# A change to a kernel

A Trainium2 kernel in raw Bass. Each change is traced through the code before it is run; then its result is given, and at the end why.

## The inputs

From the reference program:

~~~python
D_MODEL = 1024
BATCH = 1
SEQ = 1024
DEPTH = 2
DEC_BATCH = 8
DEC_SEQ = 4
PAST_LEN = 8192
PAGE_SIZE = 128
N_EVEN = (DEPTH + 1) // 2
N_ODD = DEPTH // 2
EPS = 1e-6
A_CH = 256
A_CONV = 31
B_HEAD_DIM = 64
B_HPG = 4
B_WINDOWS = (128, 512, 2048)
B_DILATIONS = (1, 4, 16)
B_GROUPS = 3
B_HEADS = B_GROUPS * B_HPG
B_SUB_WINDOW = 128
B_BLOCK = 128
N_BUCKETS = 32
MAX_DISTANCE = 2048
C_CH = 512
C_CONV = 3
D_CH = 512
D_GROUPS = 4
D_GROUP_CH = D_CH // D_GROUPS
D_CHUNK = 128
FFN_HIDDEN = -(-8 * D_MODEL // (3 * 256)) * 256
E_IN = 2 * A_CH + 3 * B_HEADS * B_HEAD_DIM
E_OUT_IN = A_CH + B_HPG * B_HEAD_DIM
O_IN = 3 * C_CH + 2 * D_CH
O_OUT_IN = C_CH + D_CH
kernel_name = "hybrid_confconv_dilattn_shortconv_gmlp_step"
~~~

The reference program's inputs, by name, type and shape:

~~~text
x_prompt: float32 [1, 1024, 1024]
x_sample: float32 [8, 4, 1024]
c_prompt: float32 [1, 1024]
c_sample: float32 [8, 1024]
state_a_conv: float32 [1, 8, 30, 256]
cache_b_kv0: float32 [1, 8, 128, 2, 4, 64]
cache_b_kv1: float32 [1, 8, 512, 2, 4, 64]
cache_b_kv2: float32 [1, 8, 2048, 2, 4, 64]
state_c_conv: float32 [1, 8, 2, 512]
rel_bias_table: float32 [32, 12]
ada_w: float32 [2, 1024, 6144]
ada_b: float32 [2, 6144]
norm_mix_g: float32 [2, 1024]
norm_ffn_g: float32 [2, 1024]
ffn_w_gate_up: float32 [2, 1024, 5632]
ffn_w_down: float32 [2, 2816, 1024]
final_norm_g: float32 [1024]
e_w_in: float32 [1, 1024, 2816]
a_conv_w: float32 [1, 31, 256]
a_conv_b: float32 [1, 256]
a_ln_g: float32 [1, 256]
a_ln_b: float32 [1, 256]
e_w_out: float32 [1, 512, 1024]
o_w_in: float32 [1, 1024, 2560]
c_conv_w: float32 [1, 3, 512]
c_conv_b: float32 [1, 512]
d_ln_g: float32 [1, 512]
d_ln_b: float32 [1, 512]
d_spatial_w: float32 [1, 4, 128, 128]
d_spatial_b: float32 [1, 4, 128]
o_w_out: float32 [1, 1024, 1024]
~~~

## The kernel

This version passes the check below. Parts that the changes do not touch are left out, as marked.

~~~python
from contextlib import ExitStack
from dataclasses import dataclass
import numpy as np
import concourse.bass as bass
from concourse import mybir
F32 = mybir.dt.float32
F32R = mybir.dt.float32r
ALU = mybir.AluOpType
ACT = mybir.ActivationFunctionType
AX_X = mybir.AxisListType.X
P = 128
D_MODEL = 1024
KT = D_MODEL // P
SEQ = 1024
NB, NS = 8, 4
S_TOK = NB * NS
TOK = SEQ + S_TOK
BLK = TOK // 3
LAST = SEQ - 2 * BLK
DILATIONS = (1, 4, 16)
WINDOWS = (128, 512, 2048)
HPG, DH = 4, 64
A_CH, A_CONV = 256, 31
C_CONV = 3
FFN = 2816
GROUPS = FFN // 256
N_BUCKETS, MAX_DISTANCE = 32, 2048
EPS = 1e-6
MASKED = -1e30
REL = 383
EXT_A = A_CONV - 1
EXT_C = C_CONV - 1
ADA_UNITS = 2 * 6 * D_MODEL // 256
V_ADA, V_MIX, V_FFN, V_FIN, V_AW, V_AB, V_ALG, V_ALB, V_CW, V_CB, V_DLG, V_DLB, V_ALL = (
    0, 96, 112, 128, 136, 198, 200, 202, 204, 216, 220, 224, 228)
def t5_bucket(dist):
    n = np.maximum(np.asarray(dist, dtype=np.int64), 0)
    exact = N_BUCKETS // 2
    large = exact + (np.log(np.maximum(n, 1) / exact) / np.log(MAX_DISTANCE / exact)
                     * (N_BUCKETS - exact)).astype(np.int32)
    return np.where(n < exact, n, np.minimum(large, N_BUCKETS - 1)).astype(np.int32)
def shape_constants():
    ident = np.eye(P, dtype=np.float32)
    rel = 255 - np.arange(REL)
    ok = (rel >= 0) & (rel <= P)
    prompt = np.zeros((N_BUCKETS + 1, 3, REL), np.float32)
    for g, d in enumerate(DILATIONS):
        prompt[t5_bucket(rel * d)[ok], g, np.nonzero(ok)[0]] = 1.0
        prompt[N_BUCKETS, g, ~ok] = MASKED
# ... lines 50 to 59 left out
    for g in (1, 2):
        dist = np.concatenate([(P - j) * DILATIONS[g], np.zeros(S_TOK, np.int64)])
        onehot[t5_bucket(dist), 3 + g, np.arange(160)] = 1.0
    mask[:, 0, :P] = np.where(j[None, :] >= row_s[:, None], 0.0, MASKED)
    mask[:, 0, P:] = np.where((col_b[None] == row_b[:, None]) & (col_s[None] <= row_s[:, None]), 0.0, MASKED)
    own = (col_b[None] == row_b[:, None]) & (col_s[None] == row_s[:, None])
    mask[:, 1:, P:] = np.where(own, 0.0, MASKED)[:, None]
    return {"ident": ident, "rel_prompt": prompt, "rel_sample": onehot, "mask_sample": mask, "row_step": steps,
            "pair_sum": np.tile(np.eye(S_TOK, 9, dtype=np.float32), (4, 1))}
@dataclass(eq=False)
class Item:
    kind: str
    raw: int = None
    unit: int = None
    big: int = None
    misc: int = None
    weights: str = ""
    col: int = 0
    role: str = ""
    layer: int = 0
    gate: int = 0
    src: str = ""
    slot: int = 0
    ready: int = 0
    first: int = None
    g: int = None
    i: int = 0
    j: int = None
    n: int = 0
    which: object = 0
    nt: int = 0
    taps: tuple = ()
    k: int = 0
    k_tiles: list = None
    vec: int = 0
    c: int = 0
# ... lines 96 to 98 left out
    x: int = 0
    v: int = 0
    new: int = 0
    qk: object = None
    tr: dict = None
    pv: object = None
    kt: int = 0
    rows: int = 0
    tp: int = 0
    tn: int = 0
    tok: int = 0
    out: int = 0
def key_tiles(g, sb):
    return 2 if (g == 0 and sb > 0) or (g == 1 and sb % 2 == 1) else 1
def make_plan():
    n = {"unit": 0, "big": 0, "misc": 0, "norm": 0}
    def take(what, count=1):
        n[what] += count
        return n[what] - count
    items = []
    ada_units, ada_open = [], []
    def ada_out():
        while ada_open:
            items.append(Item("ada_out", k=ada_open.pop().k, misc=take("misc")))
    def ada():
        ada_out()
        if len(ada_units) < ADA_UNITS:
            ada_units.append(Item("ada", k=len(ada_units), misc=take("misc")))
            ada_open.append(ada_units[-1])
            items.append(ada_units[-1])
    def dense(kind, weights, col, **kw):
        items.append(Item(kind, weights=weights, col=col, unit=take("unit"),
                          big=take("big", 2 if kind == "project" else 8), **kw))
    items.append(Item("setup", vec=take("misc"), c=take("misc"), ext=take("misc")))
# ... lines 133 to 137 left out
    def norm(layer, which):
        items.append(Item("norm", layer=layer, which=which, n=take("norm"), big=take("big")))
# ... lines 140 to 144 left out
    for g in range(3):
        for j, role in enumerate("qkv"):
            if g == 2 and role == "v":
                items.append(Item("ln_sum", which="a", nt=2))
            dense("project", "e_w_in", 2 + 3 * j + g, role=role, g=g)
            if tap < A_CONV and role != "v":
                last_tap = min(A_CONV, tap + (6 if role == "q" else 5))
                items.append(Item("conv", taps=(tap, last_tap)))
                tap = last_tap
        k_tiles = {0: [7], 1: [1, 3, 5, 7], 2: list(range(8))}[g]
        items.append(Item("tokens", g=g, v=take("misc", 8), new=take("misc"), k_tiles=k_tiles,
                          k=take("misc", len(k_tiles))))
        qk, tr, pv = {}, {}, {}
        for i in range(16 + 3):
# ... lines 159 to 171 left out
            if g == 2 and i == 12:
                items.append(Item("sample_load"))
    while len(ada_units) < ADA_UNITS:
        ada()
    ada_out()
    items.append(Item("x_back"))
    items.append(Item("sample", new=take("misc"), qk=take("big"), kt=take("misc", 8 * 5), rows=take("misc"),
                      tp=take("misc"), tn=take("misc"), pv=take("big")))
    dense("down", "e_w_out", 0, layer=0, gate=2, src="mid", slot=0, ready=1)
    items.append(Item("combine", big=take("big", 2)))
    dense("down", "e_w_out", 1, layer=0, gate=2, src="mid", slot=1, ready=2)
    items.append(Item("gate_sample", layer=0, gate=2))
    def ffn(layer):
        norm(layer, 1)
        as_made = n["norm"] - 1
        for g in range(GROUPS + 1):
            if g < GROUPS:
                dense("project", "ffn_w_gate_up", g, role="f_gate", layer=layer, j=g, **({"first": as_made} if g == 0 else {}))
                dense("project", "ffn_w_gate_up", GROUPS + g, role="f_up", layer=layer, j=g)
            if g >= 1:
                dense("down", "ffn_w_down", g - 1, layer=layer, gate=5, src="hidden", slot=(g - 1) % 2, j=g - 1)
        items.append(Item("gate_sample", layer=layer, gate=5))
    ffn(0)
# ... lines 195 to 202 left out
    for j in range(2):
        dense("project", "o_w_in", 8 + j, role="d_v", j=j)
    dense("down", "o_w_out", 0, layer=1, gate=2, src="mid", slot=0, ready=3)
    items.append(Item("ln_sum", which="d", nt=4))
    dense("down", "o_w_out", 1, layer=1, gate=2, src="mid", slot=1, ready=4)
    items.append(Item("ln_mean", which="d", nt=4, big=take("big")))
    dense("project", "o_w_in", 6, role="d_u", j=0)
    items.append(Item("d_load", misc=take("misc")))
    items.append(Item("ln_var", which="d", nt=4, big=take("big")))
    dense("project", "o_w_in", 7, role="d_u", j=1)
    items.append(Item("spatial", tok=take("misc", 9), big=take("big", 4)))
    for j in range(2):
        dense("down", "o_w_out", 2 + j, layer=1, gate=2, src="h", slot=j, ready=5 + j)
    items.append(Item("gate_sample", layer=1, gate=2))
    ffn(1)
    items.append(Item("final", n=take("norm"), big=take("big"), out=take("big", 9)))
    return items
def build_trunk(nc: bass.Bass, A: dict, O: dict):
    plan = make_plan()
    NRAW = 2
    def align(n):
        return (n + 31) // 32 * 32
    base = (nc.sbuf_base + 31) // 32 * 32
    top = [base]
    TILE4 = TOK * 4
    def region(nbytes):
        top[0] += nbytes
        return top[0] - nbytes
    R_X, R_HH, R_HL = region(KT * TILE4), region(KT * TILE4), region(KT * TILE4)
    R_MH, R_ML = region(4 * TILE4), region(4 * TILE4)
    R_W = region(6 * 8192)
    R_T = region(KT * TILE4 // 2)
    def at(name, off, shape, dt=F32):
        return nc.alloc_sbuf_tensor_at(name, shape, dt, offset=off)[:]
    small = [top[0]]
    def keep(name, shape, dt=F32):
        size = (int(np.prod(shape[1:])) * 4 + 31) // 32 * 32
        small[0] += size
        return at(name, small[0] - size, shape, dt)
    x = at("x", R_X, [P, KT, TOK])
    h_hi = at("h_hi", R_HH, [P, KT, TOK], F32R)
    h_lo = at("h_lo", R_HL, [P, KT, TOK], F32R)
    mid_hi = at("mid_hi", R_MH, [P, 2, 2, TOK], F32R)
    mid_lo = at("mid_lo", R_ML, [P, 2, 2, TOK], F32R)
    w_raw = [at(f"w_raw{s}", R_W + 8192 * s, [P, 2048]) for s in range(NRAW)]
    w_hi = [at(f"w_hi{s}", R_W + 8192 * (2 + s), [P, 2048], F32R) for s in range(2)]
    w_lo = [at(f"w_lo{s}", R_W + 8192 * (4 + s), [P, 2048], F32R) for s in range(2)]
    tmp = at("tmp", R_T, [P, 4, TOK])
    ident = keep("ident_sb", [P, P])
    mean_w = keep("mean_w", [P, P])
    pair_sum = keep("pair_sum_sb", [P, 9])
    vecs = keep("vecs", [P, V_ALL + 1])
    eps = vecs[:, V_ALL:V_ALL + 1]
    cs = keep("cs", [P, KT, S_TOK])
    small_cs = small[0] - 1024
    mod = keep("mod", [P, 12, KT, 9])
    acc_s = keep("acc_s", [P, KT, S_TOK])
    new_qk = keep("new_qk", [P, 512])
    q_new = at("q_new", small[0] - 2048, [P, 3, 2, S_TOK])
# ... lines 262 to 324 left out
    d_x = nc.dram_tensor("scratch_x", (P, KT * TOK), F32, kind="Internal").ap()
    d_rel = nc.dram_tensor("scratch_rel", (12, P * 384), F32, kind="Internal").ap()
    d_bias = nc.dram_tensor("scratch_bias_s", (P, 480), F32, kind="Internal").ap()
    d_o = nc.dram_tensor("scratch_o", (3, SEQ, 264), F32, kind="Internal").ap()
    d_kv = nc.dram_tensor("scratch_kv", (3, S_TOK, 512), F32, kind="Internal").ap()
    with ExitStack() as ctx:
        ps = ctx.enter_context(nc.psum_tensor("ps", [P, 8, 512], F32))
        def big(t):
            return ps[:, 3 * (t % 2):3 * (t % 2) + 3, :]
        def misc(q):
            return ps[:, 6 + q % 2, :]
        def sem(name):
            return ctx.enter_context(nc.semaphore(name))
        in_loaded, x_loaded, tabs_loaded = sem("in_loaded"), sem("x_loaded"), sem("tabs_loaded")
        raw_loaded = [sem(f"raw_loaded{s}") for s in range(NRAW)]
        w_hi_done, w_lo_done = sem("w_hi_done"), sem("w_lo_done")
        x_done = sem("x_done")
        big_ready, misc_ready = sem("big_ready"), sem("misc_ready")
# ... lines 343 to 372 left out
        def big_evacuated(e, t):
            e.wait_ge(big_free[t % 2], t // 2 + 1)
        def misc_evacuated(e, q):
            e.wait_ge(misc_free[q % 2], q // 2 + 1)
        def in_blocks(dst, tile, do):
            do(dst[:, 0:2 * BLK].rearrange("p (b n) -> p b n", b=2), tile[:, 0:2, 0:BLK])
            return do(dst[:, 2 * BLK:TOK], tile[:, 2, 0:BLK])
        def blocks(ap):
            return ap.rearrange("p (b n) -> p b n", b=3)
        unit_end = {}
        for it in plan:
            if it.kind in ("project", "down"):
                unit_end[it.unit] = (big_ready, it.big + (2 if it.kind == "project" else 8))
        attends = [it for it in plan if it.kind == "attend"]
        dense_items = [it for it in plan if it.kind in ("project", "down")]
        LO_DVE = (0, 2, 4, 6)
        def hi_made(e, n, k):
            e.wait_ge(nhi_act, 8 * n + k + 1)
        def lo_made(e, n, k):
            own = [j for j in range(KT) if (j in LO_DVE) == (k in LO_DVE)]
            e.wait_ge(h_dve if k in LO_DVE else h_pool, len(own) * n + own.index(k) + 1)
        squares_after = {}
        for i, it in enumerate(plan):
            if it.kind == "gate_sample":
                last = plan[i - 1]
                squares_after[last.big] = plan[i + 1].n
        def sq_tile(n, k):
            return tmp[:, 2, 0:SEQ] if k == 0 else tmp[:, 3, 0:SEQ] if k % 2 else (sq_first if n == 0 else tmp[:, 0, :])[:, 0:SEQ]
        ada_outs = [it for it in plan if it.kind == "ada_out"]
        x_tiles = [it.x for it in plan if it.kind == "x_in"]
        raw_of, raw_freed, raws = {}, [], 0
        for it in plan:
            if it.kind == "ada":
                it.raw, raws = raws, raws + 1
                raw_freed.append((misc_ready, it.misc + 1))
                continue
            u = {"rel": 0, "project": (it.unit or 0) + 1, "down": (it.unit or 0) + 1}.get(it.kind)
            if u in unit_end:
                raw_of[u], raws = raws, raws + 1
                raw_freed.append((w_lo_done, u + 1))
        ada_misc = {it.k: it.misc for it in plan if it.kind == "ada"}
        by_role = {(it.role, it.j or it.g or 0): it for it in dense_items if it.kind == "project" and it.role[0:2] != "f_"}
        K_STORES = (2, 4, 8)
        def hidden_done(it, m):
            return 2 * GROUPS * it.layer + 2 * it.j + m + 1
        def positions(g, ap):
            return ap.rearrange("p (r n) -> p r n", r=DILATIONS[g])
        def cache_cols(ap, g, a, b, s):
            v = ap.rearrange("p (h t) -> p h t", h=HPG)[:, 2 * a:2 * a + 2, :]
            return v[:, :, NS * b:NS * b + NS] if g == 0 else v[:, :, NS * b + s:NS * b + s + 1]
        CACHE_TILES = [(0, 0)] + [(1, s) for s in range(NS)] + [(2, s) for s in range(NS)]
        sample_item = next(it for it in plan if it.kind == "sample")
        state_item = next(it for it in plan if it.kind == "a_state")
        c_in_misc = {it.j: it.misc for it in plan if it.kind == "c_state_in"}
        c_conv_misc = {it.j: it.misc for it in plan if it.kind == "c_conv"}
        def o_stores(step):
            return 16 * sum(2 if n >= 32 else 1 for n in range(step % 4, step + 1, 4))
        block = ctx.enter_context(nc.Block())
        @block.sync
        def _(sp):
            def as_project(w):
                return w.rearrange("p (k n) -> p k n", k=KT)
            def as_down(w):
                return w.rearrange("p (k n) -> p k n", k=2)
            def load_raw(r, view, src):
                if r >= NRAW:
                    sp.wait_ge(*raw_freed[r - NRAW])
                sp.dma_start(view(w_raw[r % NRAW]), src).then_inc(raw_loaded[r % NRAW], 16)
            def columns(w, c):
                return w.rearrange("(k p) n -> p k n", p=P)[:, :, 256 * c:256 * c + 256]
            sp.dma_start(ident, A["ident"]).then_inc(in_loaded, 16)
            sp.dma_start(pair_sum, A["pair_sum"]).then_inc(in_loaded, 16)
            for part, names in enumerate((
                    ("ada_b",), ("norm_mix_g", "norm_ffn_g", "final_norm_g"),
                    ("a_conv_w", "a_conv_b", "a_ln_g", "a_ln_b", "c_conv_w", "c_conv_b", "d_ln_g", "d_ln_b"))):
                row = 0
                for name in names:
                    flat = A[name]
                    if len(flat.shape) == 2:
                        flat = flat.rearrange("a b -> (a b)")
                    elif len(flat.shape) == 3:
                        flat = flat.rearrange("a b c -> (a b c)")
                    k = flat.shape[0] // P
                    sp.dma_start(vrow[row:row + k, part, :], flat.rearrange("(r n) -> r n", n=P)).then_inc(in_loaded, 16)
                    row += k
            sp.dma_start(c_rows[0:1, :], A["c_prompt"]).then_inc(in_loaded, 16)
            sp.dma_start(c_rows[1:9, :], A["c_sample"]).then_inc(in_loaded, 16)
            v_last = by_role["v", 2]
            def load_cache(c):
                kv, b = divmod(c, NB)
                if c == 0:
                    sp.wait_ge(big_ready, v_last.big + 2)
                elif 3 <= c < NB + 3:
                    sp.wait_ge(misc_ready, sample_item.kt + 5 * (c - 3) + 5)
                elif c >= NB + 3:
                    sp.wait_ge(v_used, c - 3 - NB + 1)
                rows = [A[f"cache_b_kv{g}"][0, b, :, kv].rearrange("w h e -> w (h e)") for g in range(3)]
                sp.dma_start(cache[:, c % 3, 0, :], rows[0]).then_inc(cache_loaded[c % 3], 16)
                sp.dma_start(cache[:, c % 3, 1:5, :], rows[1].rearrange("(j s) e -> j s e", s=4))\
                    .then_inc(cache_loaded[c % 3], 16)
                sp.dma_start(cache[:, c % 3, 5:9, :], rows[2].rearrange("(j s) e -> j s e", s=16)[:, 0:NS, :])\
                    .then_inc(cache_loaded[c % 3], 16)
            dense_at = {it.unit: it for it in plan if it.unit is not None}
            def load_unit(u):
                it = dense_at.get(u)
                if it is None:
                    return
                w = A[it.weights][it.layer if it.weights[0:3] == "ffn" else 0]
                if it.kind == "project":
                    load_raw(raw_of[u], as_project, columns(w, it.col))
                else:
                    load_raw(raw_of[u], as_down, w[256 * it.col:256 * it.col + 256, :].rearrange("(k p) n -> p k n", p=P))
            after_v = 0
            for it in plan:
                if it.kind == "rel":
                    load_unit(0)
                elif it.kind == "ada":
                    if it.k == 1:
                        for n in range(8):
                            sp.dma_start(x_tok[:, n, :], A["x_prompt"][0, n * P:(n + 1) * P, :]).then_inc(x_loaded, 16)
                        sp.dma_start(xs_tok, A["x_sample"].rearrange("b s d -> (b s) d")).then_inc(x_loaded, 16)
                    after_v += raw_of.get(v_last.unit, raws) < it.raw
                    if after_v == 4:
                        for c in range(3):
                            load_cache(c)
                    layer, cb = divmod(it.k, 24)
                    load_raw(it.raw, as_project, columns(A["ada_w"][layer], cb))
                elif it.kind in ("project", "down"):
                    load_unit(it.unit + 1)
                elif it.kind == "sample":
                    for c in range(3, 2 * NB):
                        load_cache(c)
            fin = plan[-1]
            for n in range(9):
                big_evacuated(sp, fin.out + n)
                if n < 8:
                    sp.dma_start(O["y_prompt"][0, n * P:(n + 1) * P, :], y_rows[:, n, :]).then_inc(y_stored, 16)
                else:
                    sp.dma_start(O["y_sample"].rearrange("b s d -> (b s) d"), y_rows[0:S_TOK, n, :])\
                        .then_inc(y_stored, 16)
            sp.wait_ge(y_stored, 16 * 9)
            sp.wait_ge(st_stored, 16 * 2)
            sp.wait_ge(kv_stored, 16 * 6)
            sp.wait_ge(k_stored, 16 * K_STORES[2])
            sp.wait_ge(cst_stored, 16 * 4)
            sp.wait_ge(vd_stored, 16)
            sp.wait_ge(caches_moved, 16 * 3 * NB)
            sp.wait_ge(x_stored, 16)
            sp.wait_ge(rel_stored, 32)
            for s in range(4):
                sp.wait_ge(o_stored[s], o_stores(47 - 3 + s))
        @block.scalar
        def _(act):
            def split_hi(u):
                r = raw_of[u]
                act.wait_ge(raw_loaded[r % NRAW], 16 * (r // NRAW + 1))
                if u >= 2:
                    act.wait_ge(*unit_end[u - 2])
                act.activation(w_hi[u % 2], w_raw[r % NRAW], ACT.Copy).then_inc(w_hi_done, 1)
            def evacuate(t, func, dst, **kw):
                act.wait_ge(big_ready, t + 1)
                return act.activation(blocks(dst), big(t)[:, :, 0:BLK], func, **kw).then_inc(big_free[t % 2], 1)
            def square(n, k):
                if k >= 3:
                    act.wait_ge(sq_summed, 8 * n + k - 2)
                act.activation(sq_tile(n, k), x[:, k, 0:SEQ], ACT.Square).then_inc(sq_made, 1)
            def squares(t0):
                if t0 in squares_after:
                    for m in range(KT):
                        big_evacuated(act, t0 + m)
                        square(squares_after[t0], m)
            for it in plan:
# ... lines 545 to 549 left out
                elif it.kind == "ada":
                    if it.k == 8:
                        act.wait_ge(x_stored, 16)
                    act.wait_ge(misc_ready, it.misc + 1)
                    act.activation(ada_rows[it.k >= 8], misc(it.misc)[:, 0:256], ACT.Copy)\
                        .then_inc(misc_free[it.misc % 2], 1)
                elif it.kind == "x_in":
                    if it.k % 2:
                        act.wait_ge(big_ready, it.x + 1)
                        act.activation(x[:, it.k, 0:SEQ].rearrange("p (b n) -> p b n", b=2), big(it.x)[:, 0:2, :], ACT.Copy)
                        act.activation(x[:, it.k, SEQ:TOK], big(it.x)[:, 2, 0:S_TOK], ACT.Copy)\
                            .then_inc(big_free[it.x % 2], 1)
                    big_evacuated(act, it.x)
                    square(0, it.k)
                elif it.kind in ("norm", "final"):
# ... lines 565 to 568 left out
                    for k in range(KT if it.kind == "norm" else 0):
# ... lines 570 to 576 left out
                        else:
                            act.activation(nt[:, k, 0:SEQ], nt[:, k, 0:SEQ], ACT.Identity, bias=shift).then_inc(aff_made, 1)
                            act.wait_ge(aff_made, 4 * n + k // 2 + 1)
                            act.activation(h_hi[:, k, 0:SEQ], nt[:, k, 0:SEQ], ACT.Copy).then_inc(nhi_act, 1)
                        if k == 0:
                            act.wait_ge(affs_made, n + 1)
                            act.activation(h_hi[:, :, SEQ:TOK], nt[:, :, SEQ:TOK], ACT.Copy).then_inc(xs_hi, 1)
                    if it.kind == "final":
                        for m in range(1, 9, 2):
# ... lines 586 to 589 left out
                elif it.kind == "project":
                    if it.unit + 1 in unit_end:
                        split_hi(it.unit + 1)
                    for m in range(2):
# ... lines 594 to 600 left out
                        elif it.role == "f_up":
                            big_evacuated(act, t)
                            act.activation(mid_hi[:, it.j % 2, m, :], tmp[:, m, :], ACT.Copy).then_inc(hid_hi, 1)
                        elif it.role == "q":
                            d, g = DILATIONS[it.g], it.g
# ... lines 606 to 628 left out
                        elif it.role == "c_out":
                            big_evacuated(act, t)
                            act.activation(mid_hi[:, it.j, m, :], tmp[:, m, :], ACT.Copy).then_inc(mixed_hi, 1)
                elif it.kind == "down":
                    if it.unit + 1 in unit_end:
                        split_hi(it.unit + 1)
                    squares(it.big)
                elif it.kind == "a_state":
                    for m, (n, w) in enumerate(((EXT_A, 256), (120, 512))):
                        act.wait_ge(misc_ready, it.misc + m + 1)
                        act.activation(st_out[0:n, m:m + w // 256, :].rearrange("p a n -> p (a n)"),
                                       misc(it.misc + m)[0:n, 0:w], ACT.Copy).then_inc(misc_free[(it.misc + m) % 2], 1)
                    misc_evacuated(act, it.misc)
                    act.dma_start(O["a_conv_prompt"][0, 0], st_out[0:EXT_A, 0, :]).then_inc(st_stored, 16)
# ... lines 643 to 645 left out
                elif it.kind == "tokens":
# ... lines 647 to 649 left out
                    for n in range(len(it.k_tiles)):
                        q = it.k + n
                        act.wait_ge(misc_ready, q + 1)
                        act.activation(k_rows[:, n, :], misc(q)[:, 0:256], ACT.Copy).then_inc(misc_free[q % 2], 1)
                    for q in (it.v + 6, it.v + 7, it.new, it.k + len(it.k_tiles) - 1, it.k + max(0, len(it.k_tiles) - 2)):
                        misc_evacuated(act, q)
# ... lines 656 to 667 left out
                    W = WINDOWS[g]
# ... lines 669 to 716 left out
                elif it.kind == "ln_var":
# ... lines 718 to 722 left out
                    for m in range(it.nt):
                        act.wait_ge(ln_scaled, 2 if it.which == "a" else first + m + 1)
                        G, B = (V_ALG, V_ALB) if it.which == "a" else (V_DLG, V_DLB)
                        if it.which == "a":
                            act.activation(s if m == 0 else q, v[:, m, :], ACT.Silu, bias=vecs[:, B + m:B + m + 1],
                                           scale=vecs[:, G + m:G + m + 1]).then_inc(ln_out, 1)
                            act.wait_ge(ln_out, m + 1)
                            act.activation(mid_hi[:, 0, m, :], s if m == 0 else q, ACT.Copy).then_inc(mixed_hi, 1)
                        else:
                            act.activation(v[:, m, :], v[:, m, :], ACT.Identity, bias=vecs[:, B + m:B + m + 1],
                                           scale=vecs[:, G + m:G + m + 1]).then_inc(ln_out, 1)
                elif it.kind == "sample":
                    for n in range(1, 40, 2):
                        q = it.kt + n
                        act.wait_ge(misc_ready, q + 1)
                        w = P * (2 if n % 5 == 4 else 4)
                        act.activation(kTs[:, n % 2, 0:w], misc(q)[:, 0:w], ACT.Copy).then_inc(misc_free[q % 2], 1)
                    act.wait_ge(s_max, 1)
                    act.activation(p_s, p_s, ACT.Exp, bias=den_s[:, 0:1], accum_out=den_s[:, 1:2]).then_inc(s_exp, 1)
# ... lines 742 to 746 left out
                elif it.kind == "combine":
                    for a in range(2):
# ... lines 749 to 751 left out
                        if a == 0:
                            big_evacuated(act, sample_item.pv)
                        act.activation(mid_hi[:, 1, a, SEQ:TOK], att_s[:, a, :], ACT.Copy).then_inc(mixed_hi, 1)
                elif it.kind == "c_conv":
                    if it.j:
# ... lines 757 to 767 left out
                elif it.kind == "spatial":
                    for n in range(1, 8, 2):
                        q = it.tok + n
                        act.wait_ge(misc_ready, q + 1)
                        act.activation(vd_tok[:, n, :], misc(q), ACT.Copy).then_inc(misc_free[q % 2], 1)
                    misc_evacuated(act, it.tok + 8)
                    act.dma_start(O["d_v_sample"][0].rearrange("b s c -> (b s) c"), vd_new).then_inc(vd_stored, 16)
                    for g in range(4):
                        act.wait_ge(yd_made, g + 1)
                        act.activation(h_hi[:, g, :], ln_t[:, g % 2, :], ACT.Copy).then_inc(mixed_hi, 1)
        @block.vector
        def _(dve):
            link = [0]
            def own(ins):
                link[0] += 1
                ins.then_inc(dve_link, 1)
                dve.wait_ge(dve_link, link[0])
            ln_adds, x_dones = [0], [0]
            def add_square(n, k):
                if k >= 1:
                    dve.wait_ge(sq_made, 8 * n + k + 1)
                    if k >= 2:
                        dve.wait_ge(sq_summed, 8 * n + k - 1)
                    dve.tensor_tensor(tmp[:, 2, 0:SEQ], tmp[:, 2, 0:SEQ], sq_tile(n, k), ALU.add).then_inc(sq_summed, 1)
            def evacuate_down(t0, layer, gate):
                for m in range(KT):
                    t, g = t0 + m, mod[:, 6 * layer + gate, m, 0:1]
                    dve.wait_ge(big_ready, t + 1)
                    for dst, src in ((x[:, m, 0:2 * BLK].rearrange("p (b n) -> p b n", b=2), big(t)[:, 0:2, 0:BLK]),
                                     (x[:, m, 2 * BLK:SEQ], big(t)[:, 2, 0:LAST])):
                        dve.scalar_tensor_tensor(dst, src, g, dst, ALU.mult, ALU.add)
                    dve.tensor_tensor(acc_s[:, m, :], big(t)[:, 2, LAST:BLK], acc_s[:, m, :], ALU.add)\
                        .then_inc(big_free[t % 2], 1)
                    if t0 in squares_after and m >= 1:
                        add_square(squares_after[t0], m - 1)
            def low(dst, hi, src):
                return dve.tensor_tensor(dst, src, hi.bitcast(F32), ALU.subtract)
            for it in plan:
# ... lines 806 to 853 left out
                elif it.kind in ("norm", "final"):
# ... lines 855 to 874 left out
                    def scaled(k):
                        dve.scalar_tensor_tensor(nt[:, k, 0:SEQ], x[:, k, 0:SEQ], mod[:, c, k, 0:1], rs[:, 0:SEQ],
                                                 ALU.mult, ALU.mult).then_inc(xn_made, 1)
# ... lines 878 to 894 left out
                    for k in range(KT + 1):
                        if k + 2 < KT:
                            scaled(k + 2)
                        if k - 1 in LO_DVE:
                            hi_made(dve, n, k - 1)
                            dve.scalar_tensor_tensor(h_lo[:, k - 1, 0:SEQ], nt[:, k - 1, 0:SEQ], mod[:, c - 1, k - 1, 0:1],
                                                     h_hi[:, k - 1, 0:SEQ].bitcast(F32), ALU.add, ALU.subtract).then_inc(h_dve, 1)
                elif it.kind == "project":
                    for m in range(2):
# ... lines 904 to 907 left out
                        T = big(t)
# ... lines 909 to 957 left out
                elif it.kind in ("conv", "c_conv"):
# ... lines 959 to 973 left out
                    for k in taps:
                        for m in range(2):
                            w = vecs[:, w0 + width * k + col + m:w0 + width * k + col + m + 1]
                            for sample in range(2):
# ... lines 978 to 983 left out
                                else:
                                    dve.wait_ge(done, before - 4 + 2 * m + sample + 1)
                                    ins = dve.scalar_tensor_tensor(dst, src, w, dst, ALU.mult, ALU.add)
                                ins.then_inc(done, 1)
# ... lines 988 to 1078 left out
                elif it.kind == "sample":
# ... lines 1080 to 1103 left out
                    own(dve.reciprocal(den_s[:, 2:3], den_s[:, 1:2]))
                    dve.tensor_scalar(p_s, p_s, den_s[:, 2:3], None, ALU.mult).then_inc(s_norm, 1)
                    dve.wait_ge(misc_ready, it.tn + 1)
                    dve.tensor_copy(pT_n.rearrange("p g r -> p (g r)"), misc(it.tn)[0:S_TOK, 0:384])\
                        .then_inc(misc_free[it.tn % 2], 1)
                    rows = nat.rearrange("p g n a c -> p g (n a) c")
                    C = comb
# ... lines 1111 to 1126 left out
                    O_ = [rows[:, g, :, 0:128].rearrange("p n (h d) -> p n h d", h=2) for g in range(3)]
# ... lines 1128 to 1167 left out
                    def mixed(g):
                        t, y = it.big + g, ln_t[:, g % 2, :]
                        dve.wait_ge(big_ready, t + 1)
                        dve.tensor_tensor(y[:, 0:SEQ].rearrange("p (n i) -> p n i", i=P),
                                          big(t)[:, 0:2, :].rearrange("p b (n i) -> p (b n) i", i=P),
                                          bs_b[:, g, :].unsqueeze(1).to_broadcast([P, 8, P]), ALU.add)
                        dve.tensor_tensor(y[:, SEQ:TOK].rearrange("p (b s) -> p b s", b=NB),
                                          big(t)[:, 2, 0:S_TOK].rearrange("p (b s) -> p b s", b=NB),
                                          bs_b[:, g, 0:NS].unsqueeze(1).to_broadcast([P, NB, NS]), ALU.add)\
                            .then_inc(big_free[t % 2], 1)
                        big_evacuated(dve, t)
                        dve.tensor_tensor(y, y, u_fm[:, g, :], ALU.mult).then_inc(yd_made, 1)
                    def mixed_lo(g):
                        dve.wait_ge(mixed_hi, 8 + g + 1)
                        dve.wait_ge(yd_made, g + 1)
                        ins = low(h_lo[:, g, :], h_hi[:, g, :], ln_t[:, g % 2, :])
                        if g % 2:
                            ins.then_inc(mixed_ready, 1)
                        else:
                            own(ins)
# ... lines 1188 to 1197 left out
                        mixed_lo(g - 1)
                    mixed_lo(3)
        @block.gpsimd
        def _(pool):
            link = [0]
            def own(ins):
                link[0] += 1
                ins.then_inc(pool_link, 1)
                pool.wait_ge(pool_link, link[0])
            splits = [0]
            def split_lo(u):
                pool.wait_ge(w_hi_done, u + 1)
                pool.tensor_tensor(w_lo[u % 2], w_raw[raw_of[u] % NRAW], w_hi[u % 2].bitcast(F32), ALU.subtract)\
                    .then_inc(w_lo_done, 1)
                splits[0] = u + 1
            def splits_done():
                pool.wait_ge(w_lo_done, splits[0])
            def move_caches(b):
                for g in range(3):
                    W = WINDOWS[g]
                    src = A[f"cache_b_kv{g}"][0, b, NS:W].rearrange("w k h e -> (w k h e)")
                    dst = O[f"kv{g}_sample"][0, b, 0:W - NS].rearrange("w k h e -> (w k h e)")
                    pool.dma_start(dst.rearrange("(n c) -> n c", c=2048), src.rearrange("(n c) -> n c", c=2048))\
                        .then_inc(caches_moved, 16)
            moved = [0]
            for it in plan:
                if it.kind == "setup":
                    pool.dma_start(tab, A["rel_bias_table"]).then_inc(tabs_loaded, 16)
# ... lines 1226 to 1316 left out
        def _(pe):
            def big_slot(t):
                if t >= 2:
                    pe.wait_ge(big_free[t % 2], t // 2)
            def misc_slot(q):
                if q >= 2:
                    pe.wait_ge(misc_free[q % 2], q // 2)
            def dense_tile(t, K, w, x_hi, x_lo):
                big_slot(t)
                for k in range(K):
                    for n, (wt, xt) in enumerate(((w(w_hi_s, k), x_hi), (w(w_hi_s, k), x_lo), (w(w_lo_s, k), x_hi))):
                        for b in range(3):
                            mm = pe.matmul(big(t)[:, b, 0:BLK], wt, xt[:, k, b * BLK:b * BLK + BLK],
                                           start=(k == 0 and n == 0), stop=(k == K - 1 and n == 2))
                mm.then_inc(big_ready, 1)
            w_hi_s, w_lo_s = 0, 1
            def project(u, t):
                pe.wait_ge(w_lo_done, u + 1)
                halves = [w[u % 2].rearrange("p (k n) -> p k n", k=KT) for w in (w_hi, w_lo)]
                for m in range(2):
                    dense_tile(t + m, KT, lambda s, k: halves[s][:, k, m * P:m * P + P], h_hi, h_lo)
            def project_as_made(u, t, n):
                pe.wait_ge(w_lo_done, u + 1)
                halves = [w[u % 2].rearrange("p (k n) -> p k n", k=KT) for w in (w_hi, w_lo)]
                for m in range(2):
                    big_slot(t + m)
                for k in range(KT):
                    hi_made(pe, n, k)
                    if k == 0:
                        pe.wait_ge(xs_hi, n + 1)
                    for step, (s, xt) in enumerate(((0, h_hi), (1, h_hi), (0, h_lo))):
                        if step == 2:
                            lo_made(pe, n, k)
                            if k == 0:
                                pe.wait_ge(xs_lo, n + 1)
                        for m in range(2):
                            for b in range(3):
                                mm = pe.matmul(big(t + m)[:, b, 0:BLK], halves[s][:, k, m * P:m * P + P],
                                               xt[:, k, b * BLK:b * BLK + BLK],
                                               start=(k == 0 and step == 0), stop=(k == KT - 1 and step == 2))
                            if k == KT - 1 and step == 2:
                                mm.then_inc(big_ready, 1)
            def down(u, t, x_hi, x_lo):
                pe.wait_ge(w_lo_done, u + 1)
                halves = [w[u % 2].rearrange("p (k n) -> p k n", k=2) for w in (w_hi, w_lo)]
                for m in range(KT):
                    dense_tile(t + m, 2, lambda s, k: halves[s][:, k, m * P:m * P + P], x_hi, x_lo)
            def mean(t, src):
                big_slot(t)
                for b in range(3):
                    mm = pe.matmul(big(t)[:, b, 0:BLK], mean_w, src[:, b * BLK:b * BLK + BLK], start=True, stop=True)
                mm.then_inc(big_ready, 1)
            for it in plan:
                if it.kind == "setup":
                    pe.wait_ge(in_loaded, 16 * 16)
                    pe.wait_ge(consts_made, 1)
                    col = 0
                    for part, n in enumerate((V_MIX, V_AW - V_MIX, V_ALL - V_AW)):
                        mm = pe.transpose(misc(it.vec)[:, col:col + n], vrow[0:n, part, :], ident[0:n, 0:n])
                        col += n
# ... lines 1377 to 1403 left out
                            .then_inc(misc_ready, 1)
                    for n in range(2):
                        q = it.rels + n
                        misc_slot(q)
                        for s in range(3):
                            mm = pe.matmul(misc(q)[:, 160 * s:160 * s + 160],
                                           tab_s[:, max(0, 3 * n + s - 3)].rearrange("k h t -> k (h t)"),
                                           oh_s[:, 3 * n + s, :], start=True, stop=True)
                        mm.then_inc(misc_ready, 1)
                elif it.kind == "ada":
                    if it.k == 0:
                        misc_evacuated(pe, next(i.c for i in plan if i.kind == "setup"))
                    pe.wait_ge(raw_loaded[it.raw % NRAW], 16 * (it.raw // NRAW + 1))
                    misc_slot(it.misc)
                    w = w_raw[it.raw % NRAW].rearrange("p (k n) -> p k n", k=KT)
                    for k in range(KT):
                        j = S_TOK * (k % 4)
                        mm = pe.matmul(misc(it.misc)[j:j + S_TOK, 0:256], cs[:, k, :], w[:, k, :],
                                       start=(k < 4), stop=(k >= 4), skip_group_check=True)
                    mm.then_inc(misc_ready, 1)
                elif it.kind == "ada_out":
                    misc_evacuated(pe, ada_misc[it.k])
                    misc_slot(it.misc)
                    for m in range(2):
                        mm = pe.matmul(misc(it.misc)[:, 9 * m:9 * m + 9], ada_rows[it.k >= 8][:, m * P:m * P + P], pair_sum,
                                       start=True, stop=True)
                    mm.then_inc(misc_ready, 1)
# ... lines 1431 to 1443 left out
                elif it.kind == "project":
                    if it.first is None:
                        project(it.unit, it.big)
                    else:
                        project_as_made(it.unit, it.big, it.first)
                elif it.kind == "down":
                    if it.src == "hidden":
# ... lines 1451 to 1453 left out
                    if it.src in ("mid", "hidden"):
                        down(it.unit, it.big, mid_hi[:, it.slot], mid_lo[:, it.slot])
                    else:
                        down(it.unit, it.big, h_hi[:, 2 * it.slot:2 * it.slot + 2, :], h_lo[:, 2 * it.slot:2 * it.slot + 2, :])
                elif it.kind == "a_state":
                    for s in range(2):
# ... lines 1460 to 1652 left out
_OUTS = [("y_prompt", (1, 1024, 1024)), ("y_sample", (8, 4, 1024)), ("a_conv_prompt", (1, 1, 30, 256)),
# ... lines 1654 to 1657 left out
def kernel(**inputs):
# ... lines 1659 to 1662 left out
    for name, a in {**inputs, **shape_constants()}.items():
        a = np.ascontiguousarray(a)
        arrays[f"in_{name}"] = a
        A[name] = nc.dram_tensor(f"in_{name}", a.shape, mybir.dt.from_np(a.dtype), kind="ExternalInput").ap()
    for name, shape in _OUTS:
        O[name] = nc.dram_tensor(f"out_{name}", shape, F32, kind="ExternalOutput").ap()
# ... lines 1669 to 1672 left out
~~~

## The check

Each version is built for the chip and then run in the instruction-level simulator with its race detector on. The run must end, and the outputs must be finite and agree with the reference within bounds. A version can fail by a data race, a semaphore race, a deadlock, NaN or inf, wrong values, a read of memory that it has not written, or a refusal by the build. The simulator fills memory that was never written with NaN and refuses most reads of bytes that still belong to an earlier tile. The race detector takes semaphore waits and drains, with what follows from them, as order. Queue order serves between TensorE's matmuls and transposes, except in the row-tile case below; on another engine it does not order a compute instruction's write after an earlier compute instruction's read, whatever the distance. It also counts as data races, when nothing orders them, two engines on one PSUM bank and 32-partition quadrant, reads included; two matmuls from different row tiles of one tiling mode into one bank and quadrant; and two Pool instructions in which different Q7 cores both read or both write the same 16 partitions, the cores being counted from each operand's start partition. A wait on an engine's compute instruction covers its earlier compute instructions. Most reads of SBUF or PSUM bytes last written under another tensor's name are refused, padding included.

## Change 1, to the kernel above

~~~diff
--- before.py
+++ after.py
@@ -219,7 +219,7 @@
     return items
 def build_trunk(nc: bass.Bass, A: dict, O: dict):
     plan = make_plan()
-    NRAW = 2
+    NRAW = 3
     def align(n):
         return (n + 31) // 32 * 32
     base = (nc.sbuf_base + 31) // 32 * 32
@@ -230,7 +230,7 @@
         return top[0] - nbytes
     R_X, R_HH, R_HL = region(KT * TILE4), region(KT * TILE4), region(KT * TILE4)
     R_MH, R_ML = region(4 * TILE4), region(4 * TILE4)
-    R_W = region(6 * 8192)
+    R_W = region((NRAW + 2) * 8192)
     R_T = region(KT * TILE4 // 2)
     def at(name, off, shape, dt=F32):
         return nc.alloc_sbuf_tensor_at(name, shape, dt, offset=off)[:]
@@ -245,8 +245,8 @@
     mid_hi = at("mid_hi", R_MH, [P, 2, 2, TOK], F32R)
     mid_lo = at("mid_lo", R_ML, [P, 2, 2, TOK], F32R)
     w_raw = [at(f"w_raw{s}", R_W + 8192 * s, [P, 2048]) for s in range(NRAW)]
-    w_hi = [at(f"w_hi{s}", R_W + 8192 * (2 + s), [P, 2048], F32R) for s in range(2)]
-    w_lo = [at(f"w_lo{s}", R_W + 8192 * (4 + s), [P, 2048], F32R) for s in range(2)]
+    w_lo = [at(f"w_lo{s}", R_W + 8192 * s, [P, 2048], F32R) for s in range(NRAW)]
+    w_hi = [at(f"w_hi{s}", R_W + 8192 * (NRAW + s), [P, 2048], F32R) for s in range(2)]
     tmp = at("tmp", R_T, [P, 4, TOK])
     ident = keep("ident_sb", [P, P])
     mean_w = keep("mean_w", [P, P])
@@ -409,7 +409,7 @@
             u = {"rel": 0, "project": (it.unit or 0) + 1, "down": (it.unit or 0) + 1}.get(it.kind)
             if u in unit_end:
                 raw_of[u], raws = raws, raws + 1
-                raw_freed.append((w_lo_done, u + 1))
+                raw_freed.append(unit_end[u])
         ada_misc = {it.k: it.misc for it in plan if it.kind == "ada"}
         by_role = {(it.role, it.j or it.g or 0): it for it in dense_items if it.kind == "project" and it.role[0:2] != "f_"}
         K_STORES = (2, 4, 8)
@@ -1207,7 +1207,7 @@
             splits = [0]
             def split_lo(u):
                 pool.wait_ge(w_hi_done, u + 1)
-                pool.tensor_tensor(w_lo[u % 2], w_raw[raw_of[u] % NRAW], w_hi[u % 2].bitcast(F32), ALU.subtract)\
+                pool.tensor_tensor(w_lo[raw_of[u] % NRAW], w_raw[raw_of[u] % NRAW], w_hi[u % 2].bitcast(F32), ALU.subtract)\
                     .then_inc(w_lo_done, 1)
                 splits[0] = u + 1
             def splits_done():
@@ -1332,12 +1332,12 @@
             w_hi_s, w_lo_s = 0, 1
             def project(u, t):
                 pe.wait_ge(w_lo_done, u + 1)
-                halves = [w[u % 2].rearrange("p (k n) -> p k n", k=KT) for w in (w_hi, w_lo)]
+                halves = [w.rearrange("p (k n) -> p k n", k=KT) for w in (w_hi[u % 2], w_lo[raw_of[u] % NRAW])]
                 for m in range(2):
                     dense_tile(t + m, KT, lambda s, k: halves[s][:, k, m * P:m * P + P], h_hi, h_lo)
             def project_as_made(u, t, n):
                 pe.wait_ge(w_lo_done, u + 1)
-                halves = [w[u % 2].rearrange("p (k n) -> p k n", k=KT) for w in (w_hi, w_lo)]
+                halves = [w.rearrange("p (k n) -> p k n", k=KT) for w in (w_hi[u % 2], w_lo[raw_of[u] % NRAW])]
                 for m in range(2):
                     big_slot(t + m)
                 for k in range(KT):
@@ -1358,7 +1358,7 @@
                                 mm.then_inc(big_ready, 1)
             def down(u, t, x_hi, x_lo):
                 pe.wait_ge(w_lo_done, u + 1)
-                halves = [w[u % 2].rearrange("p (k n) -> p k n", k=2) for w in (w_hi, w_lo)]
+                halves = [w.rearrange("p (k n) -> p k n", k=2) for w in (w_hi[u % 2], w_lo[raw_of[u] % NRAW])]
                 for m in range(KT):
                     dense_tile(t + m, 2, lambda s, k: halves[s][:, k, m * P:m * P + P], x_hi, x_lo)
             def mean(t, src):
~~~

### Trace

1. The hunks, in order.
 - `NRAW = 3`: the raw ring goes from 2 to 3 slots, so `raw_loaded` becomes three semaphores and every `r % NRAW` and `r - NRAW` changes.
 - `R_W = region((NRAW + 2) * 8192)`: 5 slots of 8192 bytes instead of 6.
 - `w_lo` gets NRAW slots at `R_W + 8192 * s`, the addresses of `w_raw`; `w_hi` moves to slots 3 and 4.
 - `raw_freed.append(unit_end[u])`: the wait before a slot is reloaded changes from `w_lo_done` to `big_ready`.
 - `split_lo` writes `w_lo[raw_of[u] % NRAW]`.
 - `project`, `project_as_made` and `down` read `w_lo` at the same index.

2. Layout. `w_raw` and `w_lo` share bytes 0 to 24575 of `R_W`, and `w_hi` takes 24576 to 40959, so 5 * 8192 = 40960 bytes hold everything. The region shrinks by 8192 bytes, so these printed regions need no more space. Lines 262 to 324 are left out, so other overlays on `R_W` cannot be judged.

3. Is the subtraction legal in place? Output and first input are the same 2048 four-byte elements per partition, in the same order, in SBUF, on GpSimd. Each Q7 core serves its own 16 partitions of every operand, as the Trainium skill's GPSIMD reference states, so no core reads another's output. An element is read before its own result is written to the same place. This holds.

4. Names and readers. The DMA writes under `w_raw`. `split_hi` and the ada matmul read `w_raw`; `split_lo` reads it and writes `w_lo`; the PE then reads `w_lo`.
 Does ACT still read `w_raw` while Pool overwrites it? `pool.wait_ge(w_hi_done, u + 1)` waits for that activation to complete. Does the PE read too early? `pe.wait_ge(w_lo_done, u + 1)` closes that. A later load writes the bytes under `w_raw` again before any `w_raw` read. Naming and order hold.

5. `w_hi` reuse is still by `u % 2`, guarded by `act.wait_ge(*unit_end[u - 2])`. The `raw_loaded` targets `16 * (r // NRAW + 1)` in ACT and PE follow NRAW. For r = 0, 1, 2 the target is 16 on three different semaphores; for r = 3 it is 32 on the first. A second load into a slot is issued only after its previous user's release, so increments of two loads on one semaphore do not mix.

6. Is the new release late enough? With `w_lo` in the raw slot, the slot is in use until the unit's last matmul. `unit_end[u]` is `big_ready` at `it.big + 2` for a project and `it.big + 8` for a down, the completion of that unit's last tile. As data protection it is right. Whether it can always be reached is a separate question.

7. Run the ring for dense units in a row. At item u, SP issues the load of u + 1 as raw r. With no ada between, raw r - 3 belongs to unit u - 2, whose end needs no later load. For example, in `ffn` the load of unit u + 1 waits for the end of u - 2 while u - 1 and u are already loaded. This advances.

8. Now the ring with ada items between. The numbering loop gives unit u + 1 its raw at item u, before any ada that follows item u. Let v be `v_last` (g = 2, role "v"), and let r0 be the raw of the next unit, the first `down` on `e_w_out`. Any ada after item v gets r0+1, r0+2, r0+3 and so on. How many such ada items precede that down? Lines 159 to 171 are left out, so the exact places inside the attend loop are unknown.

9. A lower bound follows from printed lines. SP counts `after_v += raw_of.get(v_last.unit, raws) < it.raw` and loads caches 0 to 2 only at `after_v == 4`; the sample loop starts at `range(3, 2 * NB)`. Those caches must be loaded for the passing kernel, so at least four ada items have a raw above that of v.
 The raw of v is taken at the preceding dense item, g = 2 role "k". Between that item and item v the printed body appends only a possible `conv` and the `ln_sum`, no ada. So all of those four or more come after item v.
 They also precede the down, because `while len(ada_units) < ADA_UNITS: ada()` makes all 48 units before `x_back`, `sample` and `dense("down", "e_w_out", 0, ...)`.

10. Trips after item v.
 - Down unit: raw r0, loaded at item v.
 - First ada: r0+1, waits on `raw_freed[r0 - 2]`.
 - Second ada: r0+2, waits on `raw_freed[r0 - 1]`.
 - Third ada: r0+3, waits on `raw_freed[r0]`, which is now `(big_ready, down.big + 8)`.
 `load_raw` does that wait on SP itself, so SP stops there and issues nothing after it.

11. Can `big_ready` reach that value? The third ada on the PE executes `pe.wait_ge(raw_loaded[it.raw % NRAW], 16 * (it.raw // NRAW + 1))`, which only the blocked load can satisfy. The down stands later in the PE's stream, since the PE walks the same `plan` in order. Its eight tiles supply the counts `down.big + 1` to `down.big + 8`. So the PE waits for SP's load, and SP's load waits for the PE's later matmuls.

12. Does the old condition break the cycle in the passing code? There the entry for r0 was `(w_lo_done, u + 1)`, met by Pool once ACT had split the loaded weights. `split_hi(it.unit + 1)` stands at item v on ACT, ahead of the ada items, so no matmul of the down was needed. The change of release introduces the cycle, and a third slot only puts it off by one ada. An earlier similar stop after `rel` depends on lines left out and is not needed.

13. Weighing. The in-place subtraction and the names hold, and no race appears in the printed accesses. The circular wait between SP's load r0+3 and the PE's ada is certain on every schedule unless an unseen place stops first in the same way. Forecast: the run deadlocks.

Verdict before the run: it deadlocks (chance of passing: 3 in 100).

### Result

The version deadlocked.

~~~text
DeadlockException: Deadlock detected!
simulate(): machine quiescent with 27 timeline(s) still parked — deadlock:
  core 0 I-192: parked on SemWait { wait: SyncWait { sync_type: semaphore, id: 109, ant_name: Some("big_ready"), wait_mode: sem_ge_imm, wait_value: Some(21), wait_reg: None }, receive_overhead_ns: 0 }
  core 0 I-2300: parked on SemWait { wait: SyncWait { sync_type: semaphore, id: 110, ant_name: Some("misc_ready"), wait_mode: sem_ge_imm, wait_value: Some(54), wait_reg: None }, receive_overhead_ns: 7 }
  core 0 I-4629: parked on SemWait { wait: SyncWait { sync_type: semaphore, id: 106, ant_name: Some("w_hi_done"), wait_mode: sem_ge_imm, wait_value: Some(7), wait_reg: None }, receive_overhead_ns: 35 }
[cut]
~~~

## Trying a fix

Steps 10 and 11 found this cycle. `w_hi_done` 7 is `split_lo(6)` on Pool, so the stop comes before `v_last`; `big_ready` 21 is likely SP's wait for unit 5's end, and `misc_ready` 54 a PE result. The message is cut. An ada must skip the slot held for a later unit.

~~~diff
--- before.py
+++ after.py
@@ -401,14 +401,18 @@
         ada_outs = [it for it in plan if it.kind == "ada_out"]
         x_tiles = [it.x for it in plan if it.kind == "x_in"]
-        raw_of, raw_freed, raws = {}, [], 0
-        for it in plan:
+        unit_at = {it.unit: i for i, it in enumerate(plan) if it.unit is not None}
+        raw_of, raw_freed, turns = {}, {}, [(-1, s) for s in range(NRAW)]
+        def next_raw(end, release):
+            r = min(turns)[1]
+            turns[r % NRAW] = (end, r + NRAW)
+            raw_freed[r] = release
+            return r
+        for i, it in enumerate(plan):
             if it.kind == "ada":
-                it.raw, raws = raws, raws + 1
-                raw_freed.append((misc_ready, it.misc + 1))
+                it.raw = next_raw(i, (misc_ready, it.misc + 1))
                 continue
             u = {"rel": 0, "project": (it.unit or 0) + 1, "down": (it.unit or 0) + 1}.get(it.kind)
             if u in unit_end:
-                raw_of[u], raws = raws, raws + 1
-                raw_freed.append(unit_end[u])
+                raw_of[u] = next_raw(unit_at[u], unit_end[u])
         ada_misc = {it.k: it.misc for it in plan if it.kind == "ada"}
         by_role = {(it.role, it.j or it.g or 0): it for it in dense_items if it.kind == "project" and it.role[0:2] != "f_"}
@@ -492,5 +496,5 @@
                             sp.dma_start(x_tok[:, n, :], A["x_prompt"][0, n * P:(n + 1) * P, :]).then_inc(x_loaded, 16)
                         sp.dma_start(xs_tok, A["x_sample"].rearrange("b s d -> (b s) d")).then_inc(x_loaded, 16)
-                    after_v += raw_of.get(v_last.unit, raws) < it.raw
+                    after_v += plan.index(v_last) < plan.index(it)
                     if after_v == 4:
                         for c in range(3):
~~~

Each load takes the slot whose user ends first in the plan. At most one later or current unit holds a slot, so with three slots every reload waits only for earlier PE work. Raw numbers keep slot and turn in `r % NRAW` and `r // NRAW`, so the semaphore targets still fit. The `after_v` count keeps its meaning. The remaining risk is an unseen overlay on the shrunken `R_W`, or a race hidden by the stop. A pass is likely. Chance of passing: 77 in 100.

The patched version passed the check.

The pass confirms that the run ends without the cycle and that the in-place `w_lo` and the release `unit_end[u]` work; the patched version was not run on a chip. The patch cures the fault and adds no order beyond slot reuse. It gives up only the fixed rotation of slots and keeps all of the change. The naming of unit 5 was a guess at left-out plan lines. No hunk was tested alone.

## Why change 1 failed

The rule is the code's own wait cycle: a wait before a load may not need work that stands behind that load's consumer in the same PE stream. The original release `(w_lo_done, u + 1)` needed only the two splits, not the unit's matmuls. A chip would hang too (not run): the Trainium skill's page on debugging hangs lists unsatisfiable semaphore waits as a cause, and its DMA page puts a DMA's semaphore wait on the issuing sequencer.

The trace in hindsight. Steps 10 and 11 decided it. The place differs: the trace followed the adas after `v_last`, while the stop came earlier, likely in the attend loop of g = 0. Step 13 allowed for that with "unless an unseen place stops first in the same way".

The bound of at least four adas in step 9 rests on printed lines (`after_v == 4`, `range(3, 2 * NB)`). Step 8 rightly left the exact positions open, since those lines are left out. The patched version keeps the layout, the in-place `w_lo` and the late release, so its pass bears out steps 2, 3, 4 and 6.

To carry over. When a ring slot's release is moved from an early copy to the consumer's last use, check for each load whether the wait before it needs work that stands behind that load's own consumer in the same engine's program, above all where items loaded early share the ring with items loaded in place.
